# A change to a kernel

A Trainium2 kernel in Tile for eight cores. Each change is traced through the code before it is run; then its result is given, and at the end why.

## The inputs

From the reference program:

~~~python
D_MODEL = 1024
BATCH = 1
SEQ = 2048
DEPTH = 1
MLA_HEADS = 4
MLA_NOPE = 128
MLA_ROPE = 64
MLA_V = 128
Q_LORA = D_MODEL // 4
KV_LORA = D_MODEL // 8
MLA_QK = MLA_NOPE + MLA_ROPE
MLA_WIDTH = MLA_HEADS * MLA_V
DIFF_HEADS = 4
DIFF_D = 64
DIFF_V = 2 * DIFF_D
DIFF_QK_WIDTH = DIFF_HEADS * 2 * DIFF_D
DIFF_WIDTH = DIFF_HEADS * DIFF_V
MIX_WIDTH = MLA_WIDTH + DIFF_WIDTH
IN_WIDTH = Q_LORA + KV_LORA + MLA_ROPE + 2 * DIFF_QK_WIDTH + DIFF_WIDTH
SPLITS = (Q_LORA, Q_LORA + KV_LORA, Q_LORA + KV_LORA + MLA_ROPE,
          Q_LORA + KV_LORA + MLA_ROPE + DIFF_QK_WIDTH,
          Q_LORA + KV_LORA + MLA_ROPE + 2 * DIFF_QK_WIDTH)
D_FF = 4 * D_MODEL
N_BUCKETS = 32
MAX_DISTANCE = 128
ROPE_THETA = 10000.0
EPS = 1e-6
Q_BLOCK = 128
kernel_name = "hybrid_mla_diffattn_encoder_layer"
_drawn_inputs = setup_float32
def setup_float32(seed: int = 0) -> dict:
    key = jax.random.key(0)
    ks = jax.random.split(key, 24)
    f32 = jnp.float32
    def w(k, shape, fan_in):
        return jax.random.normal(k, shape, f32) * fan_in ** -0.5
    def gain(k, shape):
        return 1.0 + 0.02 * jax.random.normal(k, shape, f32)
    L = DEPTH
    return {
        "x": jax.random.normal(ks[0], (BATCH, SEQ, D_MODEL), f32),
        "attn_norm_w": gain(ks[1], (L, D_MODEL)),
        "w_in": w(ks[2], (L, D_MODEL, IN_WIDTH), D_MODEL),
        "q_a_norm_w": gain(ks[3], (L, Q_LORA)),
        "w_uq": w(ks[4], (L, Q_LORA, MLA_HEADS * MLA_QK), Q_LORA),
        "kv_a_norm_w": gain(ks[5], (L, KV_LORA)),
        "w_ukv": w(ks[6], (L, KV_LORA, MLA_HEADS * (MLA_NOPE + MLA_V)), KV_LORA),
        "mla_q_norm_w": gain(ks[7], (L, MLA_QK)),
        "mla_k_norm_w": gain(ks[8], (L, MLA_QK)),
        "diff_q_norm_w": gain(ks[9], (L, DIFF_D)),
        "diff_k_norm_w": gain(ks[10], (L, DIFF_D)),
        "lambda_q1": 0.1 * jax.random.normal(ks[11], (L, DIFF_D), f32),
        "lambda_k1": 0.1 * jax.random.normal(ks[12], (L, DIFF_D), f32),
        "lambda_q2": 0.1 * jax.random.normal(ks[13], (L, DIFF_D), f32),
        "lambda_k2": 0.1 * jax.random.normal(ks[14], (L, DIFF_D), f32),
        "diff_out_norm_w": gain(ks[15], (L, DIFF_V)),
        "w_out": w(ks[16], (L, MIX_WIDTH, D_MODEL), MIX_WIDTH),
        "mlp_norm_w": gain(ks[17], (L, D_MODEL)),
        "w_up": w(ks[18], (L, D_MODEL, D_FF), D_MODEL),
        "w_down": w(ks[19], (L, D_FF, D_MODEL), D_FF),
        "rel_bias": 0.5 * jax.random.normal(ks[20], (N_BUCKETS, DIFF_HEADS), f32),
    }
def setup_float32(seed=0):
    import zlib
    import numpy as np
    out = dict(_drawn_inputs(seed))
    spreads = {}
    factors = {'q_a_norm_w': 8.0,
     'kv_a_norm_w': 8.0,
     'mla_q_norm_w': 8.0,
     'mla_k_norm_w': 8.0,
     'diff_q_norm_w': 4.787,
     'diff_k_norm_w': 4.698,
     'lambda_k2': 2.838,
     'diff_out_norm_w': 27.606,
     'mlp_norm_w': 9.249}
    for name, (base, spread) in spreads.items():
        noise = np.random.default_rng([zlib.crc32(name.encode()), seed]).standard_normal(out[name].shape)
        drawn = base * np.exp(spread * noise) if base else spread * noise
        out[name] = __import__('jax').numpy.asarray(drawn.astype(out[name].dtype))
    for name, factor in factors.items():
        out[name] = (out[name] * factor).astype(out[name].dtype)
    return out
def setup_inputs():
    return {k: jnp.asarray(v).astype(jnp.bfloat16) for k, v in setup_float32(0).items()}
~~~

## The kernel

This version passes the check below. Parts that the changes do not touch are left out, as marked.

~~~python
import math
import ml_dtypes
import numpy as np
import concourse.bass as bass
from concourse import mybir
from concourse.libnrt import PhysicalAddress
from concourse.replica_groups import get_dma_mask_from_physical, logical_to_physical_core_id
BF = mybir.dt.bfloat16
HF = mybir.dt.float16
F32 = mybir.dt.float32
AF = mybir.ActivationFunctionType
ALU = mybir.AluOpType
AX = mybir.AxisListType
EPS = 1e-6
ALL = [list(range(8))]
LAM_INIT = 0.2
WA = 640
WB = 896
NWARM = 8
ET = mybir.EngineType
DK, DV, DQ = 0, 256, 512
KN, KR, VV, QN, QR = 0, 256, 384, 640, 768
def input_shard_spec():
    return {"rel_bias": (None, ("core_a", "core_b"))}
def _bucket(rel):
    ret = np.where(rel > 0, 16, 0)
    n = np.abs(rel)
    large = 8 + (
        np.log(np.maximum(n, 1).astype(np.float32) / np.float32(8))
        / np.float32(math.log(16.0))
        * np.float32(8)
    ).astype(np.int32)
    large = np.minimum(large, 15)
    return ret + np.where(n < 8, n, large)
def _tables():
    bf = ml_dtypes.bfloat16
# ... lines 37 to 40 left out
    for r in range(8):
# ... lines 42 to 50 left out
        for t in range(8):
            for blk in range(2):
                for c in range(4):
                    kt = blk * 4 + c
                    v = 0.0
                    if h == 0 and kt < t - 1:
                        v = 1.0
                    if h == 1 and kt > t + 1:
                        v = -1.0
                    mask[r, t, kt * 128:(kt + 1) * 128] = v
# ... lines 61 to 75 left out
def kernel(tc, ins, outs):
# ... lines 77 to 88 left out
    def bc(ap, shape, axis):
        return ap.unsqueeze(axis).to_broadcast(shape)
    rcm = tc.sbuf_pool(name="rcv", bufs=1, side="right")
    rcv = rcm.__enter__()
    with tc.sbuf_pool(name="pers", bufs=1) as pers, tc.tile_pool(
        name="dr", bufs=1, space=bass.MemoryType.DRAM
    ) as dr:
        ident = pers.tile([128, 128], BF, name="ident")
        identh = pers.tile([128, 128], HF, name="identh")
        eps = pers.tile([128, 1], F32, name="eps")
        nln64 = pers.tile([128, 1], F32, name="nln64")
        gT = pers.tile([128, 32], F32, name="gT")
        wq = pers.tile([128, 4], F32, name="wq")
        near = rcv.tile([128, 384], HF, name="near")
        corner = pers.tile([128, 2, 128], HF, name="corner")
        nlam = pers.tile([128, 1], F32, name="nlam")
        recvA = rcv.tile([128, 8, WA], HF, name="recvA")
        recvB = rcv.tile([128, 8, WB], HF, name="recvB")
        KD = [rcv.tile([128, 2, 2, 8, 64], HF, name=f"KD{m}") for m in range(2)]
        QD = [rcv.tile([128, 2, 8, 64], HF, name=f"QD{m}") for m in range(2)]
        QM = rcv.tile([128, 2, 8, 64], HF, name="QM")
        QRZ = [rcv.tile([128, 2, 8, 64], HF, name=f"QRZ{o}") for o in range(2)]
        send2 = [rcv.tile([64, 8, 2, 128], HF, name=f"send2_{b}") for b in range(2)]
        p1m = tc.sbuf_pool(name="ph1", bufs=1)
        p1 = p1m.__enter__()
        pwm = tc.sbuf_pool(name="ph1w", bufs=2)
        pw = pwm.__enter__()
        with tc.psum_pool(name="ps1", bufs=1) as ps1:
            xt = [p1.tile([128, 1024], BF, name=f"xt{t}") for t in range(2)]
            win = p1.tile([128, 8, 1984], BF, name="win")
            w_in = ins["w_in"][0].rearrange("(k p) f -> p k f", p=128)
            rowsA = p1.tile([8, 128], BF, name="rowsA")
            rows = p1.tile([32, 128], BF, name="rows")
            nc.vector.memset(rows[:], 0.0)
            nc.scalar.dma_start(out=win[:, 0:4, 960:1472], in_=w_in[:, 0:4, 960:1472])
            nc.scalar.dma_start(out=rowsA[:], in_=ins["attn_norm_w"][0].rearrange("(k p) -> k p", p=128))
            nc.scalar.dma_start(out=identh[:], in_=idh_d[:])
            nc.scalar.dma_start(out=win[:, 4:8, 960:1472], in_=w_in[:, 4:8, 960:1472])
            for t in range(2):
# ... lines 128 to 134 left out
            wukv = p1.tile([128, 1024], BF, name="wukv")
            nc.sync.dma_start(out=wukv[:], in_=ins["w_ukv"][0])
            wuq = p1.tile([128, 2, 768], BF, name="wuq")
            nc.sync.dma_start(out=wuq[:], in_=ins["w_uq"][0].rearrange("(k p) f -> p k f", p=128))
            cs = p1.tile([128, 2, 2, 32], F32, name="cs")
            kmask = p1.tile([128, 1024], BF, name="kmask")
            sel = p1.tile([128, 2], F32, name="sel")
            oh = p1.tile([32, 512], BF, name="oh")
            tab = p1.tile([32, 1], BF, name="tab")
            lr = p1.tile([128, 2], BF, name="lr")
            lv = p1.tile([128, 4, 64], BF, name="lv")
# ... lines 146 to 178 left out
            sendA = p1.tile([128, 8, WA], HF, name="sendA")
            sendB = p1.tile([128, 8, WB], HF, name="sendB")
            sA = sendA[:].rearrange("p (g h) f -> p g h f", h=2)
            sB = sendB[:].rearrange("p (g h) f -> p g h f", h=2)
            def gtile(name="gp"):
                return ps1.tile([128, 512], F32, name=name, tag="g", bufs=5)
            def ttile(name="tp"):
                return ps1.tile([128, 1024], HF, name=name, tag="t", bufs=3)
            def gains(lo, hi):
                tp = ps1.tile([128, 1024], BF, name="gtp", tag="t", bufs=3)
                if lo == 0:
                    nc.tensor.transpose(tp[:, 0:8], rowsA[:], ident[0:8, 0:8])
                else:
                    nc.tensor.transpose(tp[:, 0:32], rows[:], ident[0:32, 0:32])
                nc.vector.tensor_copy(out=gT[:, lo:hi], in_=tp[:, lo:hi])
# ... lines 194 to 196 left out
            warm = ps1.tile([128, 512], F32, name="warm", tag="g", bufs=5)
# ... lines 198 to 200 left out
            junk = p1.tile([128, 1024], BF, name="junk")
            xT = p1.tile([128, 8, 256], HF, name="xT")
            rts = [p1.tile([128, 2], F32, name=f"r{t}") for t in range(2)]
            xns = [p1.tile([128, 1024], HF, name=f"xn{t}") for t in range(2)]
# ... lines 205 to 222 left out
            def proj(t, lo, w):
                ps = gtile()
                for k in range(8):
                    nc.tensor.matmul(
                        ps[:, :w], xT[:, k, t * 128:(t + 1) * 128], win[:, k, lo:lo + w], start=(k == 0), stop=(k == 7)
                    )
                return ps
            def dnorm_gen(t, lo):
                ps = proj(t, lo, 512)
                yield
                sq = pw.tile([128, 512], F32, name="sq")
                nc.scalar.activation(out=sq[:], in_=ps[:], func=AF.Square)
                yield
                ss = pw.tile([128, 8], F32, name="ss")
# ... lines 237 to 241 left out
                nrm = pw.tile([128, 512], HF, name="nrm")
# ... lines 243 to 261 left out
            def dv_gen(t):
                ps = proj(t, 1472, 512)
                yield
                dst = sA[:, :, 0, DV + t * 128:DV + t * 128 + 128]
                nc.scalar.activation(out=dst, in_=ps[:].rearrange("p (g f) -> p g f", g=4), func=AF.Copy)
                yield
                nc.vector.tensor_copy(out=sA[:, :, 1, DV + (1 - t) * 128:DV + (1 - t) * 128 + 128], in_=dst)
            def late_gains():
                gains(8, 32)
                nc.vector.tensor_tensor(out=wq[:, 0:1], in0=gT[:, 19:20], in1=gT[:, 20:21], op=ALU.mult)
                nc.vector.tensor_tensor(out=wq[:, 1:2], in0=gT[:, 21:22], in1=gT[:, 22:23], op=ALU.mult)
                nc.vector.tensor_tensor(out=wq[:, 2:3], in0=gT[:, 23:24], in1=gT[:, 24:25], op=ALU.mult)
                nc.vector.tensor_scalar(out=wq[:, 3:4], in0=gT[:, 25:26], scalar1=1.0 - LAM_INIT, scalar2=None, op0=ALU.mult)
                yield
            ckT = p1.tile([128, 2, 384], HF, name="ckT")
            kr32 = [p1.tile([128, 64], F32, name=f"kr32_{t}") for t in range(2)]
            krr = [p1.tile([128, 64], F32, name=f"krr_{t}") for t in range(2)]
            sk = [p1.tile([128, 3], F32, name=f"sk_{t}") for t in range(2)]
            def rope(dst, src, t, n):
                c = cs[:, t, 0, :].unsqueeze(1).unsqueeze(1).to_broadcast([128, n, 2, 32])
                s_ = cs[:, t, 1, :].unsqueeze(1).unsqueeze(1).to_broadcast([128, n, 2, 32])
                a = pw.tile([128, 4, 2, 32], F32, name="ropea")
                b = pw.tile([128, 4, 2, 32], F32, name="ropeb")
                nc.gpsimd.tensor_tensor(out=a[:, :n], in0=src, in1=c, op=ALU.mult)
                nc.gpsimd.tensor_tensor(out=b[:, :n], in0=src, in1=s_, op=ALU.mult)
                nc.gpsimd.tensor_tensor(out=dst[:, :, 0, :], in0=a[:, :n, 0, :], in1=b[:, :n, 1, :], op=ALU.subtract)
                nc.gpsimd.tensor_tensor(out=dst[:, :, 1, :], in0=a[:, :n, 1, :], in1=b[:, :n, 0, :], op=ALU.add)
            def run(gens, width=3, lag=2):
                todo, act, n = list(gens), [], 0
                while todo or act:
                    if todo and len(act) < width and n % lag == 0:
                        act.append(todo.pop(0))
                    for ge in list(act):
                        if next(ge, "end") == "end":
                            act.remove(ge)
                    n += 1
            def c_gen(t):
# ... lines 299 to 305 left out
                f = pw.tile([128, 2], F32, name="fck")
                nc.scalar.activation(out=f[:], in_=st[:, 0:2], func=AF.Ln, bias=eps[:])
                nc.scalar.activation(out=f[:], in_=f[:], func=AF.Exp, scale=-0.5)
                nc.scalar.activation(out=junk[:, 384:448], in_=kr32[t][:], func=AF.Square, accum_out=st[:, 2:3])
                rope(krr[t][:].rearrange("p (n a b) -> p n a b", n=1, a=2), kr32[t][:].rearrange("p (n a b) -> p n a b", n=1, a=2), t, 1)
                yield
                ckn = pw.tile([128, 384], HF, name="ckn")
# ... lines 313 to 316 left out
                for cc_ in range(3):
                    nc.tensor.transpose(tp[:, cc_ * 128:(cc_ + 1) * 128], ckn[:, cc_ * 128:(cc_ + 1) * 128], identh[:])
                yield
                nc.vector.tensor_tensor(
# ... lines 321 to 325 left out
            run([dnorm_gen(0, 960), dnorm_gen(1, 960), dnorm_gen(0, 448), dnorm_gen(1, 448), c_gen(0), late_gains(), c_gen(1), dv_gen(0), dv_gen(1)], width=9, lag=1)
            with tc.collective(replica_groups=ALL, shared_outs=[recvA[:]], sems=1, stream="xa") as cc:
                (s,) = cc.sems
                cc.remote_dma_broadcast_einops(recvA[:], sendA[:], remote_sem=s, rearrange="R p S f -> S p R f")
                cc.wait_inc(s, 16, acquire=[recvA[:]])
        acm = tc.sbuf_pool(name="att", bufs=2, side="right")
        ap_ = acm.__enter__()
        with tc.psum_pool(name="psA", bufs=1, reuse_waits="tile") as psa:
            wp = mp = mb = None
            wmp, mmp = tc.sbuf_pool(name="wts", bufs=1, reuse_waits="tile"), tc.sbuf_pool(name="mlp", bufs=1, reuse_waits="tile")
            def open_weights():
                nonlocal wp, mp
                pwm.__exit__(None, None, None)
                p1m.__exit__(None, None, None)
                wp = wmp.__enter__()
                mp = mmp.__enter__()
                for b in range(2):
                    mixT.append(mp.tile([128, 2, 8, 64], HF, name=f"mixT{b}"))
                    xres.append(mp.tile([128, 1024], BF, name=f"xres{b}"))
                    recv2.append(mp.tile([64, 8, 2, 128], HF, name=f"recv2_{b}"))
                    for h in range(2):
                        nc.sync.dma_start(
                            out=xres[b][64 * h:64 * h + 64, :],
                            in_=x[bass.ds(pid * 64 + (h * 1024 + b * 512), 64), :],
                        )
                wo = wp.tile([128, 8, 1024], BF, name="wo")
                wup = wp.tile([128, 8, 4096], BF, name="wup")
                wu_v = ins["w_up"][0].rearrange("(k p) f -> p k f", p=128)
                loads.append((wo[:], ins["w_out"][0].rearrange("(k p) f -> p k f", p=128)))
                for c in range(8):
                    loads.append((wup[:, :, c * 512:(c + 1) * 512], wu_v[:, :, c * 512:(c + 1) * 512]))
                return wo, wup
            loads = []
            mixT, xres, recv2 = [], [], []
            wd_v = ins["w_down"][0].rearrange("(k p) f -> p k f", p=128)
            def stile(name="S"):
                return psa.tile([128, 2, 512], F32, name=name, tag="S", bufs=3)
            def ttile2(dt):
                return psa.tile([128, 1024], dt, name="tp2", tag="t", bufs=1)
            def emit_S(u, o):
                kind, t, m = u["kind"], u["t"], u["m"]
                j, blk = t % 4, t // 4
                s = stile()
                u["S"].append(s)
                rs = slice(2 * j, 2 * j + 2)
                if kind == 0:
                    for b in range(2):
                        nc.tensor.matmul(
                            s[:, b, :],
                            QM[:, blk, rs, :],
                            recvB[:, :, KN + o * 128 + b * 64:KN + o * 128 + b * 64 + 64],
                            start=True,
                            stop=False,
                        )
                    for b in range(2):
                        nc.tensor.matmul(
                            s[:, b, :], QRZ[o][:, blk, rs, :], recvB[:, :, KR + b * 64:KR + b * 64 + 64], start=False, stop=True
                        )
                else:
                    adds = [[], []]
                    if o == 0:
                        lo, hi = max(0, t * 128 - 128), min(1024, t * 128 + 256)
                        for b in range(2):
                            a0, a1 = max(lo, b * 512), min(hi, b * 512 + 512)
                            if a0 < a1:
                                off = a0 - (t * 128 - 128)
                                adds[b].append((a0 - b * 512, a1 - b * 512, near[:, off:off + a1 - a0]))
                    elif t == 0:
                        adds[1].append((384, 512, corner[:, 0, :]))
                    elif t == 7:
                        adds[0].append((0, 128, corner[:, 1, :]))
                    for b in range(2):
                        nc.tensor.matmul(
                            s[:, b, :], QD[m][:, blk, rs, :], KD[m][:, o, b], start=True, stop=(not adds[b])
                        )
                    for b in range(2):
                        for n, (a0, a1, src) in enumerate(adds[b]):
                            nc.tensor.matmul(s[:, b, a0:a1], identh[:], src, start=False, stop=True)
                nc.vector.tensor_reduce(out=u["mx"][:, o:o + 1], in_=s[:], axis=AX.XY, op=ALU.max)
            def emit_nm(u):
                sc = u["sc"]
                nc.vector.tensor_scalar(
                    out=u["mx"][:, 2:3], in0=u["mx"][:, 0:1], scalar1=u["mx"][:, 1:2], scalar2=-sc, op0=ALU.max, op1=ALU.mult
                )
            def emit_exp(u, o):
                nc.scalar.activation(
                    out=u["P"][:, o].transpose([0, 2, 1, 3]),
                    in_=u["S"][o][:].rearrange("p b (r i) -> p b r i", r=8),
                    func=AF.Exp,
                    scale=u["sc"],
                    bias=u["mx"][:, 2:3],
                    accum_out=u["st"][:, u["m"], o:o + 1],
                )
            def recvA_copies():
                for o in range(2):
                    for m in range(2):
                        pr = slice(64 * m, 64 * m + 64)
                        src = recvA[pr, :, DK + o * 128:DK + o * 128 + 128].rearrange("p r (b i) -> p b r i", b=2)
                        qsrc = recvA[pr, :, DQ:DQ + 128].rearrange("p r (b i) -> p b r i", b=2)
                        if o == 0:
                            nc.vector.tensor_copy(out=KD[m][pr, o], in_=src)
                            nc.scalar.activation(out=QD[m][pr], in_=qsrc, func=AF.Copy)
                        else:
                            nc.vector.tensor_copy(out=KD[m][pr, o], in_=src)
            def tbank(t):
                if t == 0:
                    return ttile2(HF)
                return psa.tile([128, 512], F32, name="tO", tag="O", bufs=1)[:].bitcast(HF)
            def kv_gen(t):
                knn = pw.tile([128, 512], HF, name="knn")
                krn = pw.tile([128, 4, 2, 64], HF, name="krn")
                ssk = pw.tile([128, 4], F32, name="ssk")
# ... lines 438 to 442 left out
                sq = pw.tile([128, 4, 128], F32, name="sq")
# ... lines 444 to 478 left out
            def q_gen(t):
                qnn = pw.tile([128, 512], HF, name="qnn")
                q32 = pw.tile([128, 4, 2, 32], F32, name="q32")
                qrr = pw.tile([128, 4, 2, 2, 32], HF, name="qrr")
# ... lines 483 to 487 left out
                sq = pw.tile([128, 2, 384], F32, name="sqq", bufs=1)
                nc.scalar.activation(out=sq[:], in_=ps[:, :, 0:384], func=AF.Square)
                yield
                ssq = pw.tile([128, 4], F32, name="ssq")
# ... lines 492 to 526 left out
            def xb():
                with tc.collective(replica_groups=ALL, shared_outs=[recvB[:]], sems=1, stream="xb") as cc:
                    (sm,) = cc.sems
                    cc.remote_dma_broadcast_einops(recvB[:], sendB[:], remote_sem=sm, rearrange="R p S f -> S p R f")
                    cc.wait_inc(sm, 16, acquire=[recvB[:]])
            def xb2():
                nc.gpsimd.tensor_copy(out=QM[:], in_=recvB[:, :, QN:QN + 128].rearrange("p r (b i) -> p b r i", b=2))
                for o in range(2):
                    pr = slice(64 * o, 64 * o + 64)
                    nc.gpsimd.tensor_copy(out=QRZ[o][pr], in_=recvB[pr, :, QR:QR + 128].rearrange("p r (b i) -> p b r i", b=2))
            def bias_gen():
                lrf = p1.tile([128, 4], F32, name="lrf")
                nc.vector.tensor_copy(out=lrf[:, 0:2], in_=lr[:])
                nc.vector.tensor_tensor(out=lrf[:, 2:3], in0=lrf[:, 0:1], in1=lrf[:, 1:2], op=ALU.subtract)
                nc.vector.scalar_tensor_tensor(out=lrf[:, 3:4], in0=lrf[:, 2:3], scalar=sel[:, 0:1], in1=lrf[:, 1:2], op0=ALU.mult, op1=ALU.add)
                for m, pr in ((0, slice(64, 72)), (1, slice(0, 64))):
                    nc.vector.tensor_scalar(out=KD[m][pr, 0].rearrange("p a b c -> p (a b c)"), in0=kmask[pr, :], scalar1=lrf[pr, 2:3], scalar2=8.0, op0=ALU.mult, op1=ALU.mult)
                tb = p1.tile([32, 128], BF, name="tb")
                nc.vector.tensor_copy(out=tb[:], in_=tab[:].to_broadcast([32, 128]))
                ps = stile("bp")[:, 0, :]
                nc.tensor.matmul(ps, tb[:], oh[:], start=True, stop=True)
                yield
                vrep = p1.tile([128, 512], HF, name="vrep")
                nc.vector.tensor_scalar(out=vrep[:], in0=ps, scalar1=lrf[:, 3:4], scalar2=8.0, op0=ALU.subtract, op1=ALU.mult)
                scr = dr.tile([128 * 512], HF, name="scr")
# ... lines 552 to 555 left out
                lp = p1.tile([128, 2, 64], F32, name="lp")
                nc.vector.tensor_tensor(out=lp[:], in0=lv[:, 0:4:2, :], in1=lv[:, 1:4:2, :], op=ALU.mult)
                l2 = p1.tile([128, 2], F32, name="l2")
                nc.vector.tensor_reduce(out=l2[:], in_=lp[:], axis=AX.X, op=ALU.add)
                yield
                nc.scalar.activation(out=l2[:], in_=l2[:], func=AF.Exp)
                yield
                nc.vector.tensor_scalar(out=nlam[:], in0=l2[:, 1:2], scalar1=l2[:, 0:1], scalar2=-LAM_INIT, op0=ALU.subtract, op1=ALU.add)
# ... lines 564 to 567 left out
            def emit_post(u):
                st, kind = u["st"], u["kind"]
                if kind == 1 and u["m"] == 0:
                    return
                n = 2 if kind == 1 else 1
                nc.vector.tensor_tensor(out=st[:, 0:n, 2], in0=st[:, 0:n, 0], in1=st[:, 0:n, 1], op=ALU.add)
                nc.vector.reciprocal(st[:, 0:n, 3], st[:, 0:n, 2])
                P = u["P"]
                rl2 = None
                if kind == 1:
                    cf = ap_.tile([128, 2], F32, name="cf", bufs=4)
                    nc.vector.tensor_scalar(
                        out=cf[:, 0:1], in0=st[:, 0, 2:3], scalar1=st[:, 1, 3:4], scalar2=nlam[:], op0=ALU.mult, op1=ALU.mult
                    )
                    nc.vector.tensor_scalar(out=P[:], in0=P[:], scalar1=cf[:, 0:1], scalar2=None, op0=ALU.mult)
                    rl2 = cf[:, 1:2]
                    nc.vector.tensor_scalar(
                        out=rl2, in0=st[:, 0, 3:4], scalar1=st[:, 0, 3:4], scalar2=1.0 / 128, op0=ALU.mult, op1=ALU.mult
                    )
                    for o in range(2):
                        nc.gpsimd.tensor_tensor(out=P[:, o], in0=P[:, o], in1=u["P0"][:, o], op=ALU.add)
                d = {"P": P, "t": u["t"], "kind": kind, "rl": st[:, 0, 3:4], "rl2": rl2}
                pvq.append((d, 0, step["k"] + (2 if kind else 1)))
                pvq.append((d, 1, step["k"] + (2 if kind else 1)))
            state = {"av": None, "tail": None, "ob": None}
            def emit_av(d):
                kind = d["kind"]
                rv, off = (recvB, VV) if kind == 0 else (recvA, DV)
                if "OB" not in state:
                    state["OB"] = psa.tile([128, 512], F32, name="O", tag="O", bufs=1)
# ... lines 598 to 600 left out
                for o in range(2):
                    for rr in range(8):
                        nc.tensor.matmul(
                            d["O"], d["PT"][o][:, rr, :], rv[:, rr, off + o * 128:off + o * 128 + 128], start=(o == 0 and rr == 0), stop=(o == 1 and rr == 7)
                        )
                state["ob"] = d
            def emit_ob():
                d = state["ob"]
                if d is None:
                    return
                state["ob"] = None
                kind, O = d["kind"], d["O"]
                if kind == 1:
                    sq = ap_.tile([128, 128], F32, name="osq", bufs=1)
                    ss = ap_.tile([128, 2], F32, name="oss")
                    nc.scalar.activation(out=sq[:], in_=O, func=AF.Square, accum_out=ss[:, 0:1])
                    nc.scalar.activation(out=ss[:, 0:1], in_=ss[:, 0:1], func=AF.Ln, scale=d["rl2"], bias=eps[:])
                    nc.scalar.activation(out=ss[:, 1:2], in_=ss[:, 0:1], func=AF.Exp, scale=-0.5)
                    d["ss"] = ss
                state["tail"] = d
            def emit_tail():
                d = state["tail"]
                if d is None:
                    return
                state["tail"] = None
                t, kind, O = d["t"], d["kind"], d["O"]
                j, blk = t % 4, t // 4
                done[blk] += 1
                for b in range(2):
                    pr = slice(64 * b, 64 * b + 64)
                    dst = send2[blk][:, 2 * j + b, kind, :]
                    if kind == 0:
                        nc.vector.tensor_scalar(out=dst, in0=O[pr, :], scalar1=d["rl"][pr, :], scalar2=None, op0=ALU.mult)
                    else:
                        nc.vector.tensor_scalar(out=dst, in0=O[pr, :], scalar1=d["rl"][pr, :], scalar2=d["ss"][pr, 1:2], op0=ALU.mult, op1=ALU.mult)
            def slot(eng, low=0):
                ready = [e for e in pvq if e[2] <= step["k"]]
                if len(ready) > low:
                    d, o, _ = pvq.pop(0)
                    tp = ttile2(BF)
                    for rr in range(8):
                        nc.tensor.transpose(tp[:, rr * 128:(rr + 1) * 128], d["P"][:, o, rr].rearrange("p b i -> p (b i)"), ident[:])
                    PT = ap_.tile([128, 8, 128], BF, name="PT", bufs=4)
                    flat = PT[:].rearrange("p a b -> p (a b)")
                    if eng == "v":
                        nc.vector.tensor_copy(out=flat, in_=tp[:])
                    else:
                        nc.scalar.activation(out=flat, in_=tp[:], func=AF.Copy)
                    d.setdefault("PT", []).append(PT)
                    if o == 1:
                        avq.append((d, step["n"]))
            def slot_av():
                if avq and avq[0][1] < step["n"]:
                    emit_av(avq.pop(0)[0])
            def keep_warm(n):
                if "OB" not in state:
                    state["OB"] = psa.tile([128, 512], F32, name="O", tag="O", bufs=1)
                for _ in range(n):
                    nc.tensor.matmul(state["OB"][:, 384:512], identh[:], identh[:], start=True, stop=True)
            def exchange(blk):
                with tc.collective(replica_groups=ALL, shared_outs=[recv2[blk][:]], sems=1, stream=f"x{blk}") as cc:
                    (sm,) = cc.sems
                    cc.remote_dma_broadcast_einops(recv2[blk][:], send2[blk][:], remote_sem=sm, rearrange="R p S k f -> S p R k f")
                    cc.wait_inc(sm, 16, acquire=[recv2[blk][:]])
            def mixtr(blk):
                tp = ttile2(HF)
                for kind in range(2):
                    for R in range(8):
                        c0 = kind * 512 + R * 64
                        nc.tensor.transpose(tp[:, c0:c0 + 64], recv2[blk][:, R, kind, :], identh[0:64, 0:64])
                flat = mixT[blk][:].rearrange("p a b c -> p a (b c)")
                nc.scalar.activation(out=flat[:, 0], in_=tp[:, 0:512], func=AF.Copy)
                nc.vector.tensor_scalar(out=flat[:, 1], in0=tp[:, 512:1024], scalar1=wq[:, 3:4], scalar2=None, op0=ALU.mult)
            x2s, h2Ts, uTs = {}, {}, {}
            def outproj(blk):
                x2 = (mp if blk == 0 else mb).tile([128, 1024], F32, name=f"x2_{blk}")
                x2s[blk] = x2
                ps = stile("op")
                for n in range(2):
                    for c in range(8):
                        kind, gg = c // 4, c % 4
                        nc.tensor.matmul(ps[:, n, :], mixT[blk][:, kind, 2 * gg:2 * gg + 2, :], wo[:, c, n * 512:(n + 1) * 512], start=(c == 0), stop=(c == 7))
                nc.vector.tensor_tensor(out=x2[:], in0=ps[:].rearrange("p a b -> p (a b)"), in1=xres[blk][:], op=ALU.add)
                ss = mp.tile([128, 2], F32, name="mss", bufs=2)
                jk = mp.tile([128, 1024], BF, name="mjk")
                nc.scalar.activation(out=jk[:], in_=x2[:], func=AF.Square, scale=1.0 / 32, accum_out=ss[:, 0:1])
                nc.scalar.activation(out=ss[:, 0:1], in_=ss[:, 0:1], func=AF.Ln, bias=eps[:])
                nc.scalar.activation(out=ss[:, 1:2], in_=ss[:, 0:1], func=AF.Exp, scale=-0.5)
                h2 = mp.tile([128, 1024], HF, name="h2")
                nc.vector.tensor_scalar(out=h2[:], in0=x2[:], scalar1=ss[:, 1:2], scalar2=None, op0=ALU.mult)
                return h2
            def h2tr(blk, h2):
                tp = ttile2(HF)
                for k in range(8):
                    nc.tensor.transpose(tp[:, k * 128:(k + 1) * 128], h2[:, k * 128:(k + 1) * 128], identh[:])
                h2T = (mp if blk == 0 else mb).tile([128, 8, 128], HF, name=f"h2T{blk}")
                nc.vector.tensor_tensor(out=h2T[:], in0=tp[:].rearrange("p (k c) -> p k c", k=8), in1=bc(gT[:, 8:16], [128, 8, 128], 2), op=ALU.mult)
                h2Ts[blk] = h2T
            def up_gen(blk):
                pool = mp if blk == 0 else mb
                uT = pool.tile([128, 32, 128], BF, name=f"uT{blk}")
                uTs[blk] = uT
                for fc in range(4):
                    ps = stile("up")
                    pv_ = ps[:].rearrange("p a (b c) -> p (a b) c", c=128)
                    for q in range(8):
                        for k in range(8):
                            nc.tensor.matmul(pv_[:, q, :], wup[:, k, (fc * 8 + q) * 128:(fc * 8 + q + 1) * 128], h2Ts[blk][:, k, :], start=(k == 0), stop=(k == 7))
                        if q % 2:
                            yield
                    ur = mp.tile([128, 1024], HF, name="ur", bufs=2)
                    nc.scalar.activation(out=ur[:], in_=ps[:].rearrange("p a b -> p (a b)"), func=AF.Relu)
                    nc.vector.tensor_tensor(out=uT[:, fc * 8:(fc + 1) * 8, :].rearrange("p a b -> p (a b)"), in0=ur[:], in1=ur[:], op=ALU.mult)
            DIFF = lambda t: ("d", t)
            MLA = lambda t: ("m", t)
# ... lines 716 to 720 left out
            for kd, t in order:
                if kd == "d":
                    st = None
                    for m in range(2):
                        units.append({"kind": 1, "t": t, "m": m, "sc": 0.125})
                else:
                    units.append({"kind": 0, "t": t, "m": 0, "sc": 192.0 ** -0.5})
            if True:
                run([kv_gen(0), q_gen(0), bias_gen(), kv_gen(1), q_gen(1)], width=5, lag=1)
# ... lines 730 to 733 left out
                wo, wup = open_weights()
                prev = None
                cur = None
                h2p = None
                x0 = None
                for k in range(len(units) + 1):
                    step["k"] = k
                    u = units[k] if k < len(units) else None
                    if u is not None:
                        kind, m = u["kind"], u["m"]
                        u["S"] = []
                        u["mx"] = ap_.tile([128, 4], F32, name="mx", bufs=4)
                        u["P"] = ap_.tile([128, 2, 8, 2, 64], BF, name=f"P{kind}{m}", bufs=3 if m else 2)
                        if m == 0:
                            cur = ap_.tile([128, 2, 4], F32, name="st", bufs=6)
                        else:
                            u["P0"] = units[k - 1]["P"]
                        u["st"] = cur
                        emit_S(u, 0)
                    if k < 3:
                        keep_warm(8)
                    if prev is not None:
                        emit_exp(prev, 0)
                    emit_tail()
                    step["n"] += 1
                    slot_av()
                    slot("v", 2)
                    if u is not None:
                        emit_S(u, 1)
                        emit_nm(u)
                    if prev is not None:
                        emit_exp(prev, 1)
                    slot("a")
                    emit_ob()
                    if prev is not None:
                        emit_post(prev)
                    prev = u
                    if k == 2:
                        xb2()
                    if k >= 3:
                        for _ in range(2):
                            if loads:
                                nc.gpsimd.dma_start(out=loads[0][0], in_=loads[0][1])
                                loads.pop(0)
                    if x0 is None and done[0] == 8:
                        exchange(0)
                        x0 = k
                    if x0 is not None and k == x0 + 2:
                        mixtr(0)
                    if x0 is not None and k == x0 + 3:
                        h2p = outproj(0)
                    if x0 is not None and k == x0 + 4:
                        h2tr(0, h2p)
                step["k"] = 99
                ug = up_gen(0)
                while pvq or avq or state["tail"] or state["ob"]:
                    emit_tail()
                    step["n"] += 1
                    slot_av()
                    slot("v" if step["n"] % 2 else "a")
                    emit_ob()
                    next(ug, None)
                exchange(1)
                for _ in ug:
                    pass
            msm.__exit__(None, None, None)
            acm.__exit__(None, None, None)
            rcm.__exit__(None, None, None)
            with tc.sbuf_pool(name="mlpB", bufs=1, side="right", reuse_waits="tile") as mb:
                wdn = mb.tile([128, 32, 1024], BF, name="wdn")
                for c in range(8):
                    nc.gpsimd.dma_start(out=wdn[:, c * 4:(c + 1) * 4, :], in_=wd_v[:, c * 4:(c + 1) * 4, :])
                ro = wup[:, :, 0:2048]
                pieces = [(0, 0, 512), (0, 512, 512), (1, 0, 512), (1, 512, 256), (1, 768, 256)]
                def down(blk, lo, w):
                    osb = ro[:, 0, blk * 1024 + lo:blk * 1024 + lo + w]
                    ps = stile("dn")
                    for c in range(32):
                        nc.tensor.matmul(ps[:, 0, 0:w], uTs[blk][:, c, :], wdn[:, c, lo:lo + w], start=(c == 0), stop=(c == 31))
                    nc.vector.tensor_tensor(out=osb, in0=ps[:, 0, 0:w], in1=x2s[blk][:, lo:lo + w], op=ALU.add)
                    return osb
                pem = tc.manual_schedule(engines={ET.PE})
                pem.__enter__()
                mixtr(1)
                h2p = outproj(1)
                h2tr(1, h2p)
                for _ in up_gen(1):
                    pass
                with tc.collective(replica_groups=ALL, shared_outs=[ro[:, 1:8]], sems=len(pieces), stream="out") as cc:
                    osbs = [down(*p) for p in pieces]
                    pem.__exit__(None, None, None)
                    for arm in tc.SwitchCoreId([ET.Pool, ET.SP], n=256):
                        r = arm.logical % 8
                        node = arm.node_id_4
                        base = logical_to_physical_core_id(arm.logical - r, node)
                        if r == 0:
                            cc.wait_entry_barrier(synchronizes=[ro[:, 1:8]])
                            total = sum(
                                bin(get_dma_mask_from_physical(logical_to_physical_core_id(arm.logical + q, node), base)).count("1")
                                for q in range(1, 8)
                            )
                            for n, (blk, lo, w) in enumerate(pieces):
                                cc.wait_inc(cc.sems[n], total, acquire=[ro[:, 1:8, blk * 1024 + lo:blk * 1024 + lo + w]])
                                for h in range(2):
                                    ob_ = h * 1024 + blk * 512
# ... lines 839 to 841 left out
                                    )
                        else:
                            pa = PhysicalAddress.from_phys(base, node_id=node)
                            mask = get_dma_mask_from_physical(int(arm) % 128, base)
                            for n, (blk, lo, w) in enumerate(pieces):
                                cc.remote_dma(
                                    ro[:, r, blk * 1024 + lo:blk * 1024 + lo + w],
                                    osbs[n],
                                    remote_sem=cc.sems[n],
                                    pid=pa.pnc,
                                    routing_id=pa.rid,
                                    dma_engine_mask=mask,
                                )
            mmp.__exit__(None, None, None)
            wmp.__exit__(None, None, None)
~~~

## The check

Each version is built for the chip and then run in the instruction-level simulator with its race detector on. The run must end, and the outputs must be finite and agree with the reference within bounds. A version can fail by a data race, a semaphore race, a deadlock, NaN or inf, wrong values, a read of memory that it has not written, or a refusal by the build. The simulator fills memory that was never written with NaN and refuses most reads of bytes that still belong to an earlier tile. Tile gives a tile its slot at its first write; tiles of one tag take their slots in the order in which the code first writes them, while other ready work may be reordered; a deadlock over slots is found when the kernel is built.

## Change 1, to the kernel above

~~~diff
--- before.py
+++ after.py
@@ -1,3 +1,4 @@
+import itertools
 import math
 import ml_dtypes
 import numpy as np
@@ -17,6 +18,7 @@
 WA = 640
 WB = 896
 NWARM = 8
+NCOVER = 6
 ET = mybir.EngineType
 DK, DV, DQ = 0, 256, 512
 KN, KR, VV, QN, QR = 0, 256, 384, 640, 768
@@ -108,7 +110,10 @@
         QD = [rcv.tile([128, 2, 8, 64], HF, name=f"QD{m}") for m in range(2)]
         QM = rcv.tile([128, 2, 8, 64], HF, name="QM")
         QRZ = [rcv.tile([128, 2, 8, 64], HF, name=f"QRZ{o}") for o in range(2)]
-        send2 = [rcv.tile([64, 8, 2, 128], HF, name=f"send2_{b}") for b in range(2)]
+        send2 = [rcv.tile([64, 8, 260], HF, name=f"send2_{b}") for b in range(2)]
+        for b in range(2):
+            nc.gpsimd.memset(send2[b][:, :, 256:260], 0.0)
+        ssq = [rcv.tile([128, 8], F32, name=f"ssq_{b}") for b in range(2)]
         p1m = tc.sbuf_pool(name="ph1", bufs=1)
         p1 = p1m.__enter__()
         pwm = tc.sbuf_pool(name="ph1w", bufs=2)
@@ -342,7 +347,7 @@
                 for b in range(2):
                     mixT.append(mp.tile([128, 2, 8, 64], HF, name=f"mixT{b}"))
                     xres.append(mp.tile([128, 1024], BF, name=f"xres{b}"))
-                    recv2.append(mp.tile([64, 8, 2, 128], HF, name=f"recv2_{b}"))
+                    recv2.append(mp.tile([64, 8, 260], HF, name=f"recv2_{b}"))
                     for h in range(2):
                         nc.sync.dma_start(
                             out=xres[b][64 * h:64 * h + 64, :],
@@ -573,20 +578,15 @@
                 nc.vector.tensor_tensor(out=st[:, 0:n, 2], in0=st[:, 0:n, 0], in1=st[:, 0:n, 1], op=ALU.add)
                 nc.vector.reciprocal(st[:, 0:n, 3], st[:, 0:n, 2])
                 P = u["P"]
-                rl2 = None
                 if kind == 1:
-                    cf = ap_.tile([128, 2], F32, name="cf", bufs=4)
+                    cf = ap_.tile([128, 1], F32, name="cf", bufs=4)
                     nc.vector.tensor_scalar(
                         out=cf[:, 0:1], in0=st[:, 0, 2:3], scalar1=st[:, 1, 3:4], scalar2=nlam[:], op0=ALU.mult, op1=ALU.mult
                     )
                     nc.vector.tensor_scalar(out=P[:], in0=P[:], scalar1=cf[:, 0:1], scalar2=None, op0=ALU.mult)
-                    rl2 = cf[:, 1:2]
-                    nc.vector.tensor_scalar(
-                        out=rl2, in0=st[:, 0, 3:4], scalar1=st[:, 0, 3:4], scalar2=1.0 / 128, op0=ALU.mult, op1=ALU.mult
-                    )
                     for o in range(2):
                         nc.gpsimd.tensor_tensor(out=P[:, o], in0=P[:, o], in1=u["P0"][:, o], op=ALU.add)
-                d = {"P": P, "t": u["t"], "kind": kind, "rl": st[:, 0, 3:4], "rl2": rl2}
+                d = {"P": P, "t": u["t"], "kind": kind, "rl": st[:, 0, 3:4]}
                 pvq.append((d, 0, step["k"] + (2 if kind else 1)))
                 pvq.append((d, 1, step["k"] + (2 if kind else 1)))
             state = {"av": None, "tail": None, "ob": None}
@@ -609,14 +609,10 @@
                 if d is None:
                     return
                 state["ob"] = None
-                kind, O = d["kind"], d["O"]
-                if kind == 1:
+                if d["kind"] == 1:
+                    j, blk = d["t"] % 4, d["t"] // 4
                     sq = ap_.tile([128, 128], F32, name="osq", bufs=1)
-                    ss = ap_.tile([128, 2], F32, name="oss")
-                    nc.scalar.activation(out=sq[:], in_=O, func=AF.Square, accum_out=ss[:, 0:1])
-                    nc.scalar.activation(out=ss[:, 0:1], in_=ss[:, 0:1], func=AF.Ln, scale=d["rl2"], bias=eps[:])
-                    nc.scalar.activation(out=ss[:, 1:2], in_=ss[:, 0:1], func=AF.Exp, scale=-0.5)
-                    d["ss"] = ss
+                    nc.scalar.activation(out=sq[:], in_=d["O"], func=AF.Square, scale=d["rl"], accum_out=ssq[blk][:, j:j + 1])
                 state["tail"] = d
             def emit_tail():
                 d = state["tail"]
@@ -628,11 +624,14 @@
                 done[blk] += 1
                 for b in range(2):
                     pr = slice(64 * b, 64 * b + 64)
-                    dst = send2[blk][:, 2 * j + b, kind, :]
-                    if kind == 0:
-                        nc.vector.tensor_scalar(out=dst, in0=O[pr, :], scalar1=d["rl"][pr, :], scalar2=None, op0=ALU.mult)
-                    else:
-                        nc.vector.tensor_scalar(out=dst, in0=O[pr, :], scalar1=d["rl"][pr, :], scalar2=d["ss"][pr, 1:2], op0=ALU.mult, op1=ALU.mult)
+                    dst = send2[blk][:, 2 * j + b, kind * 128:kind * 128 + 128]
+                    nc.vector.tensor_scalar(out=dst, in0=O[pr, :], scalar1=d["rl"][pr, :], scalar2=None, op0=ALU.mult)
+            def finish_send(blk):
+                q = ssq[blk]
+                nc.scalar.activation(out=q[:, 4:8], in_=q[:, 0:4], func=AF.Ln, scale=1.0 / 128, bias=eps[:])
+                nc.scalar.activation(out=q[:, 4:8], in_=q[:, 4:8], func=AF.Exp, scale=-0.5)
+                for b in range(2):
+                    nc.vector.tensor_copy(out=send2[blk][:, b:8:2, 256], in_=q[64 * b:64 * b + 64, 4:8])
             def slot(eng, low=0):
                 ready = [e for e in pvq if e[2] <= step["k"]]
                 if len(ready) > low:
@@ -660,40 +659,48 @@
             def exchange(blk):
                 with tc.collective(replica_groups=ALL, shared_outs=[recv2[blk][:]], sems=1, stream=f"x{blk}") as cc:
                     (sm,) = cc.sems
-                    cc.remote_dma_broadcast_einops(recv2[blk][:], send2[blk][:], remote_sem=sm, rearrange="R p S k f -> S p R k f")
+                    cc.remote_dma_broadcast_einops(recv2[blk][:], send2[blk][:], remote_sem=sm, rearrange="R p S f -> S p R f")
                     cc.wait_inc(sm, 16, acquire=[recv2[blk][:]])
             def mixtr(blk):
+                r2 = recv2[blk]
+                nc.vector.tensor_tensor(
+                    out=r2[:, :, 128:256], in0=r2[:, :, 128:256], in1=r2[:, :, 256:257].to_broadcast([64, 8, 128]), op=ALU.mult
+                )
+                yield
                 tp = ttile2(HF)
                 for kind in range(2):
                     for R in range(8):
                         c0 = kind * 512 + R * 64
-                        nc.tensor.transpose(tp[:, c0:c0 + 64], recv2[blk][:, R, kind, :], identh[0:64, 0:64])
+                        nc.tensor.transpose(tp[:, c0:c0 + 64], r2[:, R, kind * 128:kind * 128 + 128], identh[0:64, 0:64])
                 flat = mixT[blk][:].rearrange("p a b c -> p a (b c)")
                 nc.scalar.activation(out=flat[:, 0], in_=tp[:, 0:512], func=AF.Copy)
                 nc.vector.tensor_scalar(out=flat[:, 1], in0=tp[:, 512:1024], scalar1=wq[:, 3:4], scalar2=None, op0=ALU.mult)
             x2s, h2Ts, uTs = {}, {}, {}
-            def outproj(blk):
-                x2 = (mp if blk == 0 else mb).tile([128, 1024], F32, name=f"x2_{blk}")
+            def op_gen(blk):
+                pool = mp if blk == 0 else mb
+                x2 = pool.tile([128, 1024], F32, name=f"x2_{blk}")
                 x2s[blk] = x2
                 ps = stile("op")
                 for n in range(2):
                     for c in range(8):
                         kind, gg = c // 4, c % 4
                         nc.tensor.matmul(ps[:, n, :], mixT[blk][:, kind, 2 * gg:2 * gg + 2, :], wo[:, c, n * 512:(n + 1) * 512], start=(c == 0), stop=(c == 7))
+                    yield
                 nc.vector.tensor_tensor(out=x2[:], in0=ps[:].rearrange("p a b -> p (a b)"), in1=xres[blk][:], op=ALU.add)
                 ss = mp.tile([128, 2], F32, name="mss", bufs=2)
                 jk = mp.tile([128, 1024], BF, name="mjk")
+                yield
                 nc.scalar.activation(out=jk[:], in_=x2[:], func=AF.Square, scale=1.0 / 32, accum_out=ss[:, 0:1])
                 nc.scalar.activation(out=ss[:, 0:1], in_=ss[:, 0:1], func=AF.Ln, bias=eps[:])
                 nc.scalar.activation(out=ss[:, 1:2], in_=ss[:, 0:1], func=AF.Exp, scale=-0.5)
+                yield
                 h2 = mp.tile([128, 1024], HF, name="h2")
                 nc.vector.tensor_scalar(out=h2[:], in0=x2[:], scalar1=ss[:, 1:2], scalar2=None, op0=ALU.mult)
-                return h2
-            def h2tr(blk, h2):
+                yield
                 tp = ttile2(HF)
                 for k in range(8):
                     nc.tensor.transpose(tp[:, k * 128:(k + 1) * 128], h2[:, k * 128:(k + 1) * 128], identh[:])
-                h2T = (mp if blk == 0 else mb).tile([128, 8, 128], HF, name=f"h2T{blk}")
+                h2T = pool.tile([128, 8, 128], HF, name=f"h2T{blk}")
                 nc.vector.tensor_tensor(out=h2T[:], in0=tp[:].rearrange("p (k c) -> p k c", k=8), in1=bc(gT[:, 8:16], [128, 8, 128], 2), op=ALU.mult)
                 h2Ts[blk] = h2T
             def up_gen(blk):
@@ -734,8 +741,8 @@
                 wo, wup = open_weights()
                 prev = None
                 cur = None
-                h2p = None
                 x0 = None
+                mg = None
                 for k in range(len(units) + 1):
                     step["k"] = k
                     u = units[k] if k < len(units) else None
@@ -752,19 +759,18 @@
                         emit_S(u, 0)
                     if k < 3:
                         keep_warm(8)
+                    emit_tail()
                     if prev is not None:
                         emit_exp(prev, 0)
-                    emit_tail()
+                        emit_exp(prev, 1)
                     step["n"] += 1
-                    slot_av()
-                    slot("v", 2)
+                    slot("a")
                     if u is not None:
                         emit_S(u, 1)
                         emit_nm(u)
-                    if prev is not None:
-                        emit_exp(prev, 1)
-                    slot("a")
                     emit_ob()
+                    slot_av()
+                    slot("v")
                     if prev is not None:
                         emit_post(prev)
                     prev = u
@@ -776,27 +782,25 @@
                                 nc.gpsimd.dma_start(out=loads[0][0], in_=loads[0][1])
                                 loads.pop(0)
                     if x0 is None and done[0] == 8:
+                        finish_send(0)
                         exchange(0)
                         x0 = k
-                    if x0 is not None and k == x0 + 2:
-                        mixtr(0)
-                    if x0 is not None and k == x0 + 3:
-                        h2p = outproj(0)
-                    if x0 is not None and k == x0 + 4:
-                        h2tr(0, h2p)
+                        mg = mixtr(0)
+                    if x0 is not None and k >= x0 + 3:
+                        next(mg, None)
+                for _ in mg:
+                    pass
                 step["k"] = 99
-                ug = up_gen(0)
+                fill = itertools.chain(op_gen(0), up_gen(0))
                 while pvq or avq or state["tail"] or state["ob"]:
                     emit_tail()
                     step["n"] += 1
-                    slot_av()
                     slot("v" if step["n"] % 2 else "a")
                     emit_ob()
-                    next(ug, None)
+                    slot_av()
+                    next(fill, None)
+                finish_send(1)
                 exchange(1)
-                for _ in ug:
-                    pass
-            msm.__exit__(None, None, None)
             acm.__exit__(None, None, None)
             rcm.__exit__(None, None, None)
             with tc.sbuf_pool(name="mlpB", bufs=1, side="right", reuse_waits="tile") as mb:
@@ -812,13 +816,19 @@
                         nc.tensor.matmul(ps[:, 0, 0:w], uTs[blk][:, c, :], wdn[:, c, lo:lo + w], start=(c == 0), stop=(c == 31))
                     nc.vector.tensor_tensor(out=osb, in0=ps[:, 0, 0:w], in1=x2s[blk][:, lo:lo + w], op=ALU.add)
                     return osb
+                for _ in range(NCOVER):
+                    next(fill, None)
+                for _ in mixtr(1):
+                    next(fill, None)
+                for _ in op_gen(1):
+                    next(fill, None)
+                for _ in fill:
+                    pass
+                for _ in up_gen(1):
+                    pass
+                msm.__exit__(None, None, None)
                 pem = tc.manual_schedule(engines={ET.PE})
                 pem.__enter__()
-                mixtr(1)
-                h2p = outproj(1)
-                h2tr(1, h2p)
-                for _ in up_gen(1):
-                    pass
                 with tc.collective(replica_groups=ALL, shared_outs=[ro[:, 1:8]], sems=len(pieces), stream="out") as cc:
                     osbs = [down(*p) for p in pieces]
                     pem.__exit__(None, None, None)
~~~

### Trace

1. Hunks in order.
   - `itertools` and `NCOVER = 6` are added.
   - `send2` becomes `[64, 8, 260]` HF, with a Pool memset of columns 256:260. `ssq[2]`, `[128, 8]` F32, joins pool `rcv`.
   - `recv2` becomes `[64, 8, 260]`.
   - `emit_post` drops `rl2`, and `cf` shrinks to one column.
   - `emit_ob` writes one Square into `ssq[blk][:, j:j+1]`; `oss` is gone.
   - `emit_tail` always multiplies by `rl` only.
   - `finish_send` is new (ACT Ln and Exp, then two DVE copies).
   - `exchange` uses a flat einops string.
   - `mixtr` becomes a generator that scales `recv2` in place.
   - `outproj` and `h2tr` merge into `op_gen`.
   - The unit loop reorders tail, exps, slots, ob and av.
   - The drain loop and the last part interleave `fill`. `msm.__exit__` moves after `up_gen(1)`.

2. Algebra. Before: Ln of `rl^2/128 * sum(O^2) + eps`. Now Square with `scale=d["rl"]` gives `sum((O*rl)^2)`, and `finish_send` takes Ln with scale 1/128 plus eps, then Exp with -0.5. These are the same numbers. The factor on `O` that left `emit_tail` (`d["ss"][pr, 1:2]`) returns in `mixtr` as `r2[:, :, 256:257]`, on columns 128:256 only, the kind 1 half. It is at most 1/sqrt(1e-6) = 1000, inside fp16.

3. Does each row meet its own factor? The tail writes index `2*j + b` from partitions 64b..64b+63. `send2[blk][:, b:8:2, 256]` for b=1 names 1, 3, 5, 7, which is 2j+1 for j=0..3, fed by `q[64:128, 4:8]`. It matches. After the exchange, column 256 travels in the same row S as the data, so the receiver scales by the sender's factor for those very tokens.

4. Are all bytes written before they are read? `ssq[blk][:, 0:4]` gets column j from each kind 1 tile of the block. `done[blk] == 8` counts four tiles of two kinds in `emit_tail`, and each tail follows its ob because `state["tail"] = d` is set there. So all four columns precede `finish_send(0)`. The drain ends only when `pvq`, `avq`, tail and ob are empty, which covers `finish_send(1)`. Columns 4:8 are written by Ln before Exp reads them. `send2` columns 257:260 come from the memset, 256 from the copy, and 0:256 from tails. The Pool and DVE writes to column 256 are ordered as tile dependences.

5. Operand legality. The accumulator output is F32 in SBUF. `d["rl"]` is a `[128,1]` F32 pointer scale; the Trainium skill's ScalarE page allows scale as a per-partition pointer, and PSUM input. The copies to `send2` have a single SBUF input. The in-place multiply has both SBUF inputs starting at partition 0, so the Vector page's different-quadrant case does not arise, and its input and output patterns are identical.

6. Exchange. `recv2[blk][:]` is `[64, 8, 260]`, with four letters `R p S f` as in the `recvA` call. The wait is still 16 with `acquire=[recv2[blk][:]]`; the DVE multiply is emitted after it, and the transposes read the multiplied tile. There is no new increment on that semaphore. This closes on the acquire line.

7. Unit loop latency. Old: av and ob in one trip, tail next trip. New: av at trip k, ob at k+1 before `slot_av`, tail at the start of k+2. The av of k+1 is therefore emitted before the tail of k, so two outputs live together in the bank `OB`. `d["O"]` is chosen in left-out lines of `emit_av`. `OB` has 512 columns against 128 per output, so several slices have room, but the choice cannot be read. If slices alternate, the tail reads its own data. Groups remain consecutive in `emit_av`, 16 matmuls at a time, so a `start` in another slice clears no half-finished sum.

8. Can `state["ob"]` or `state["tail"]` be overwritten? Each trip runs tail, ob, then av, so each consumer precedes its producer. Neither is lost. The drain has the same order and ends.

9. Slots and order, taking the strictest case where `msm` fixes program order. PE per trip: S(u,0), transposes of `slot("a")`, S(u,1), av, transposes of `slot("v")`. S(u,1) needs the slot freed by `emit_exp(prev, 0)`, which precedes it and needs a `P` slot. `P00` has 2 buffers: unit MLA1 with exp at trip e is ready at e+1, and its pair leaves in "a" and "v" of e+1. MLA3's exp is at e+2, so it is free. A diff directly before three MLA units would push MLA1 to e+2, with its second half after S(u,1). The old loop then has four entries ready as well, and its "v" and "a" straddle S(u,1) the same way. The order list is left out, so nothing further can be shown; the rewritten loop drains a pair every trip and adds no such case. `P11` with 3 buffers is refilled at most every second trip and has slack.

10. `PT` with 4: at most two finished pairs wait, and av of the older comes before the fifth write. `tp2` with 1: ACT copies in "a" before the "v" transposes. `st` with 6: a diff pair k, k+1 has its tail at k+7, before the exp of that trip. Its tile and those of five later units fit.

11. Is `mg` ever None at `for _ in mg`? The old code needed `x0 + 4` inside the 25 trips, since `up_gen(0)` reads `h2Ts[0]`. The new path delays ob by one trip but empties a pair per trip rather than mostly one entry, so `x0` stays within the loop. `mixtr` has one yield, so it ends by x0+4 or in the trailing loop.

12. `fill`. `op_gen(0)` has five yields. The six `NCOVER` calls alone finish it and enter `up_gen(0)`, so `h2Ts[0]` exists and `h2`, `mjk` are consumed before `op_gen(1)`. Interleaved, `op` and `up` hold one S tile each out of 3. `tp2` is written and read inside a single step. `fill` touches only `mp`, `wp`, `gT` and PSUM, so closing `acm` and `rcm` earlier removes nothing it reads. `op_gen(1)` starts inside the `mb` block, so `mb` is bound.

13. Space at the attention peak, per partition.
   - Left: pers 1280, weights 81920, mp 39104; total 122304.
   - rcv: 768+10240+14336+8192+4096+2048+4096+8320+32 = 52128.
   - att: P 28672, PT 8192, osq 512, mx 128, st 192, cf 128; total 37824.
   - Sum: 212256, against about 212,800 (about 208 KiB). It fits by about 550 bytes on the printed tiles.
   - The earlier peak with `ph1` open cannot be totalled.

14. Weighing. No certain fault is found. The riskiest new access is the tail's read of `O` after the next av. It closes only if the left-out slice choice rotates, which `OB`'s four 128-column widths allow. Space is tight but closes. The data path for column 256 closes on `b:8:2`. The forecast is a pass.

Verdict before the run: it passes the check (chance of passing: 77 in 100).

### Result

The version passed the check.

## Why change 1 passed

A near version deadlocked:

~~~text
concourse.bass_interp.DeadlockException: Deadlock detected!
Tile tp2_1687 (needed by I-1688, InstMatmult from kernel.py::639) is waiting for a slot of tag 't' of pool 'psA' (bufs=1); all of that tag's slots are held by tp2_1666.
If the tiles on a line above must be live at the same time, raise bufs= for their tag or give some of them another tag.
Core 0, ins I-1689, InstMatmult from kernel.py::639 deadlocked waiting for instruction I-1688, InstMatmult from kernel.py::639 to start in instruction I-1689
Core 0, ins I-1690, InstMatmult from kernel.py::639 deadlocked waiting for instruction I-1688, InstMatmult from kernel.py::639 to start in instruction I-1690
[cut]
~~~

From that version to this one:

~~~diff
--- before.py
+++ after.py
@@ -112,4 +112,6 @@
         QRZ = [rcv.tile([128, 2, 8, 64], HF, name=f"QRZ{o}") for o in range(2)]
         send2 = [rcv.tile([64, 8, 260], HF, name=f"send2_{b}") for b in range(2)]
+        for b in range(2):
+            nc.gpsimd.memset(send2[b][:, :, 256:260], 0.0)
         ssq = [rcv.tile([128, 8], F32, name=f"ssq_{b}") for b in range(2)]
         p1m = tc.sbuf_pool(name="ph1", bufs=1)
@@ -671,5 +673,4 @@
                         c0 = kind * 512 + R * 64
                         nc.tensor.transpose(tp[:, c0:c0 + 64], r2[:, R, kind * 128:kind * 128 + 128], identh[0:64, 0:64])
-                yield
                 flat = mixT[blk][:].rearrange("p a b c -> p a (b c)")
                 nc.scalar.activation(out=flat[:, 0], in_=tp[:, 0:512], func=AF.Copy)
~~~

The easiest place to break is the transpose tag `t` of `psA`, which `ttile2` opens with `bufs=1`. After change 1, `mixtr` and `op_gen` are generators advanced between other users of that tag: in the drain loop `next(fill, None)`, and in the unit loop `next(mg, None)`, between trips whose `slot` calls also take `tp2`.

It holds because in `mixtr` and `op_gen` no `yield` stands between the `tp2` tile's first transpose and its last read. In `mixtr` the only `yield` comes before `tp = ttile2(HF)`; the sixteen transposes, the ACT copy and the `tensor_scalar` that empty the tile come in one step. The end of `op_gen` is likewise unbroken.

The near version had one more `yield`, between the transposes and `flat = mixT[blk]...`. `mixtr(0)` then pauses while it still holds `tp2`, and the next trip's `slot` asks for another one; the copies that would free the slot are emitted later. The message fits: `tp2_1687` waits for the one slot of tag `t`, held by `tp2_1666`, and the needy instructions are `InstMatmult`, as transposes are. Counted from the hunk headers, line 639 of the near version is the `nc.tensor.transpose` in `slot`, so the waiter is `slot`'s tile. The message does not name the holder's function, but among the users of the tag in the unit loop only `mixtr` can leave a tile with its reads not yet emitted. The deciding rule, that a full tag makes the next tile wait for a release, which deadlocks where `msm` fixes program order and the copies that would free the slot are emitted later, comes from the message and the code.

The other differing hunk, the memset of columns 256:260, concerns unwritten columns 257:260 and has no part in this deadlock.

On a chip. No chip run of this version is shown, and a pass in the simulator leaves that open.

The trace in hindsight. The forecast was right. The decisive point is step 12, "`tp2` is written and read inside a single step", which holds for `op_gen`, the only part of `fill` that takes `tp2`; for `mixtr` only step 11's "`mixtr` has one yield" touches it, without saying that the `yield` precedes `ttile2`. The deadlock risk was thus only partly closed.

Step 12 is false in "`fill` touches only `mp`, `wp`, `gT` and PSUM": `op_gen` also reads `eps` and `identh`. Both are in `pers`, which stays open, so its conclusion stands.

Step 13 counts 32 bytes for `ssq`, but there are two tiles of eight F32 values, 64 bytes. `rcv` is then 52160, the sum 212288 and the margin about 500 bytes; on the printed tiles it still fits.

Step 14 ranked the `O` slices riskiest; steps 7 and 9 rested on left-out lines of `emit_av` and the order list. The pass settles both in the simulator, and the fit in space, including the `ph1` peak that step 13 left open.

To carry over. When straight code over a pool tag with `bufs=1` becomes a generator interleaved with other users of that tag, and a manual schedule fixes the program order, check that no `yield` between a tile's first write and its last read lets another user of the tag be emitted.
